# Trunk block: GDN and HGRN mixers, Strassen MLP and gated embedding

A Trainium2 kernel in Tile, and a series of changes to it. Each change is traced through the code, then its result is given.

The kernel takes 2048 tokens in four quarters of 512 through the mixers, an output projection, an MLP and a gated embedding. Each fp32 operand of the projections and the MLP is split into a rounded F32R part and its remainder, and each product of two such tiles is three matmuls summed in one PSUM bank. The output projection runs 32 blocks of eight weight tiles, eight blocks per quarter, and the MLP uses seven-product Strassen groups. TensorE runs in the order of the code; `mm` calls `tick` once every eight matmuls, and `tick` resumes the generators that `later` placed in `agenda`, which norm, load and split the operands of coming stages. Tile sets the semaphores, and the slots of each tag, taken in code order, bound how far loads and splits run ahead.

## The inputs

The reference program's inputs, by name, type and shape:

~~~text
x: float32 [1, 2048, 1024]
p: float32 [1, 1, 2048, 256]
pre_mix_norm: float32 [1, 1024]
w_in: float32 [1, 1024, 4104]
gdn_conv: float32 [1, 4, 1536]
gdn_a_log: float32 [1, 4]
gdn_dt_bias: float32 [1, 4]
gdn_norm: float32 [1, 128]
hgrn_lb_logits: float32 [1, 512]
hgrn_norm: float32 [1, 128]
w_out: float32 [1, 1024, 1024]
post_mix_norm: float32 [1, 1024]
pre_mlp_norm: float32 [1, 1024]
w_mlp_up: float32 [1, 1024, 4096]
w_mlp_down: float32 [1, 4096, 1024]
post_mlp_norm: float32 [1, 1024]
w_ple_proj: float32 [1, 256, 1024]
ple_norm: float32 [1, 1024]
w_ple_gate: float32 [1, 1024, 1024]
~~~

## The kernel

This version passes the check below. Parts that the changes do not touch are left out, as marked.

~~~python
from contextlib import ExitStack
from functools import partial
import numpy as np
import concourse.bass as bass
import concourse.tile as tile
from concourse import mybir
from concourse._compat import with_exitstack
F32 = mybir.dt.float32
F32R = mybir.dt.float32r
BF16 = mybir.dt.bfloat16
U32 = mybir.dt.uint32
AF = mybir.ActivationFunctionType
ALU = mybir.AluOpType
AX = mybir.AxisListType
PSUM = bass.MemoryType.PSUM
DRAM = bass.MemoryType.DRAM
P = 128
T = 2048
D = 1024
KD = D // P
QT = 512
NQ = T // QT
NC = QT // P
FF = 4096
PLE = 256
EPS = 1e-6
LEVELS = (1, 2, 4, 8, 16, 32, 64)
SB = 32
NB = P // SB
GR = P // (NC * NB)
GC = SB // GR
R_PREMIX, R_POSTMIX, R_PREMLP, R_POSTMLP, R_PLE = 0, 8, 16, 24, 32
R_GNORM, R_HNORM, R_LB, R_CONV = 40, 41, 42, 46
N_ROWS = R_CONV + 48
C_IDENT, C_NEG, C_UNIT, C_MASK = 0, 1, 3, 4
N_CONST = C_MASK + len(LEVELS)
OUT_STEPS = (1, 5) + tuple(range(7, 15)) + (15, 25)
MLP_STEPS = (1, 5) + tuple(range(7, 25, 2))
A_STEPS = ((3, 6, 7, 8, 9, 10, 12, 14) + tuple(range(16, 24)) + (24, 26, 28, 30, 32, 34, 36)
           + tuple(o for c in range(38, 50, 3) for o in (c, c + 1.5, c + 2))
           + (50, 52, 54, 56, 57, 58, 60, 61))
I_STEPS = (22,)
B_STEPS = (24, 26, 28, 30, 32, 34, 36, 38, 40, 42, 43, 44, 45, 46, 48, 50, 52, 53, 54, 56, 57)
A_AHEAD = (-8, -6)
A_LAST = (A_STEPS[:16] + (24, 25, 27, 28, 29, 30, 31) + tuple(range(32, 44))
          + (44, 46, 48, 49, 50, 51, 53, 54))
B_LAST = tuple(range(24, 38)) + (39, 41, 42, 43, 44, 46, 47)
LAST = 44
# ... lines 49 to 64 left out
def trunk(ctx, tc, x, xT, pT, vecs, w_in, w_ab, gdn_a_log, gdn_dt_bias, w_out, w_up, w_down,
          w_ple, w_gate, consts, out):
    nc = tc.nc
    V, S, G, PE = nc.vector, nc.scalar, nc.gpsimd, nc.tensor
    c0 = ctx.enter_context(tc.tile_pool(name="c0", bufs=1))
    ra = ctx.enter_context(tc.tile_pool(name="ra", bufs=10))
    wctx = ctx.enter_context(ExitStack())
    wp = wctx.enter_context(tc.tile_pool(name="wp", bufs=3, side="right"))
    st = ctx.enter_context(tc.tile_pool(name="st", bufs=2))
    cp = ctx.enter_context(tc.tile_pool(name="cp", bufs=1))
    ones = cp.tile([P, P], F32R, name="ones")
    sm = ctx.enter_context(tc.tile_pool(name="sm", bufs=3))
    sm.tile([P, 16], F32, tag="pad", name="pad", bufs=1)
    dr = ctx.enter_context(tc.tile_pool(name="dr", bufs=1, space=DRAM))
    pm = ctx.enter_context(tc.tile_pool(name="pm", bufs=2, space=PSUM))
    pp = ctx.enter_context(tc.tile_pool(name="pp", bufs=4, space=PSUM))
    ph = pp
    po = ctx.enter_context(tc.tile_pool(name="po", bufs=2, space=PSUM))
    def bank(name, pool=None):
        return (pool or pm).tile([P, QT], F32, tag="ps", name=name)
    def blk(c):
        return slice(c * P, (c + 1) * P)
    mixers = ctx.enter_context(ExitStack())
    cm = mixers.enter_context(tc.tile_pool(name="cm", bufs=1))
    cst = cm.tile([P, N_CONST, P], F32, name="cst")
    rows = cp.tile([N_ROWS, P], F32, name="rows")
    dec = c0.tile([4, 2], F32, name="dec")
# ... lines 92 to 95 left out
    cols = cp.tile([P, N_ROWS], F32, name="cols")
    ple_w = c0.tile([P, KD], F32, name="ple_w")
    def col(r):
        return cols[:, r : r + 1]
    lg = cols[:, R_LB : R_LB + 4]
    lb = c0.tile([P, 4], F32, name="lb")
    lb1 = c0.tile([P, 4], F32, name="lb1")
    ha = c0.tile([P, 4], F32, name="ha")
    hna = c0.tile([P, 4], F32, name="hna")
    hb = c0.tile([P, 4], F32, name="hb")
    nexpa = c0.tile([4, 1], F32, name="nexpa")
# ... lines 107 to 121 left out
    mhalf = c0.tile([P, NC], F32, name="mhalf")
    V.memset(mhalf, -0.5)
    one = cm.tile([P, P], F32, name="one")
    V.memset(one, 1.0)
    V.tensor_copy(ones, one)
    def rsqrt(v):
        G.tensor_tensor(v, v, mhalf, ALU.pow)
    def split(t, eng, raw):
        S.activation(t[:, 0], raw, AF.Copy)
        eng.tensor_tensor(t[:, 1], raw, t[:, 0], ALU.subtract)
    def weights(name, src, k=KD):
        w = wp.tile([P, 2, k, P], F32R, tag="whl", name=f"w_{name}")
        raw = wp.tile([P, k, P], F32, tag="raw", name=f"raw_{name}", bufs=2)
# ... lines 135 to 138 left out
    def keep(key, w):
        c = dr.tile([P, 2 * KD * P], F32, name=f"cache_{key}")
        nc.sync.dma_start(c, w.bitcast(F32).rearrange("p h k n -> p (h k n)"))
        cached[key] = c
    def reload(key, name):
        w = wp.tile([P, 2, KD, P], F32R, tag="whl", name=f"w_{name}")
        nc.sync.dma_start(w.bitcast(F32).rearrange("p h k n -> p (h k n)"), cached[key])
        return w
    def gemm(ps, terms):
        n = len(terms)
        for i, (a, b) in enumerate(terms):
            PE.matmul(ps, a, b, start=i == 0, stop=i == n - 1)
    def project(ps, w, xt):
        terms = []
        for k, xk in enumerate(xt):
            terms += [(w[:, 0, k, :], xk[:, 0, :]), (w[:, 0, k, :], xk[:, 1, :]), (w[:, 1, k, :], xk[:, 0, :])]
        gemm(ps, terms)
    def operand(pool, src, name, scale=None, rsb=None, raw=None, stage=None):
        if raw is None:
            raw = stage.tile([P, QT], F32, tag="ld", name=f"raw_{name}", bufs=2)
# ... lines 159 to 161 left out
        t = pool.tile([P, 2, QT], F32R, tag="ring", name=name)
        split(t, V, raw)
        return t
    def plain(t):
        return t[:, 1].bitcast(F32)
    def split_in_place(t):
        S.activation(t[:, 0], plain(t), AF.Copy)
        V.tensor_tensor(t[:, 1], plain(t), t[:, 0], ALU.subtract)
    def squares(acc, src, k, name, eng=V):
        if acc is None:
            acc = st.tile([P, QT], F32, tag="acc", name=f"acc_{name}", bufs=3)
            S.activation(acc, src, AF.Square)
        else:
            sq = st.tile([P, QT], F32, tag="sq", name=f"sq_{name}_{k}", bufs=1)
            S.activation(sq, src, AF.Square)
            eng.tensor_tensor(acc, acc, sq, ALU.add)
        return acc
    def spread(m, name):
        rd = dr.tile([1, QT], F32, name=f"rd_{name}")
        nc.sync.dma_start(rd.rearrange("o (p n) -> (o p) n", n=NC), m)
        return rd
    def spread_load(rd, name, pool=None, tag="rsb", bufs=2):
        rsb = (pool or st).tile([P, QT], F32, tag=tag, name=f"rsb_{name}", bufs=bufs)
        nc.sync.dma_start(rsb, rd.broadcast_to([P, QT]))
        return rsb
    def row_norm(acc, scale, eps, name):
        out = []
        for _ in norm_steps(acc, scale, eps, name, out.append):
            pass
        return out[0]
    def tok(q):
        return slice(q * QT, (q + 1) * QT)
    mixd = [[dr.tile([P, QT], F32, name=f"mixd{q}_{k}") for k in range(KD)] for q in range(NQ)]
    h1d = [[dr.tile([P, QT], F32, name=f"h1d{q}_{k}") for k in range(KD)] for q in range(NQ)]
    h2d = [[dr.tile([P, QT], F32, name=f"h2d{q}_{k}") for k in range(KD)] for q in range(NQ)]
    ed = [[dr.tile([P, QT], F32, name=f"ed{q}_{k}") for k in range(KD)] for q in range(NQ)]
    ple_r = [None] * NQ
    def norm_steps(acc, scale, eps, name, done, pool=None):
        hl = st.tile([P, 2, QT], F32R, tag="hl", name=f"hl_{name}", bufs=1)
# ... lines 201 to 207 left out
        sd = dr.tile([1, QT], F32, name=f"sd_{name}")
        nc.sync.dma_start(sd, row)
        yield
        m = sm.tile([P, NC], F32, tag="m", name=f"m_{name}")
# ... lines 212 to 216 left out
        rd = dr.tile([1, QT], F32, name=f"rd_{name}")
        nc.sync.dma_start(rd.rearrange("o (p n) -> (o p) n", n=NC), m)
        done(rd)
    def stage_ple(i, name):
        raw = wp.tile([P, KD, P], F32, tag="raw", name=f"raw_{name}", bufs=2)
        nc.sync.dma_start(raw.rearrange("p (d k) n -> p d k n", k=2),
                          w_ple[4 * i : 4 * i + 4].rearrange("d p k n -> p d k n"))
        def ready(eng):
            w = wp.tile([P, 2, KD, P], F32R, tag="whl", name=f"w_{name}")
# ... lines 226 to 230 left out
    def embed_tile(q, d, w, pt, accs, pool, bufs):
        ps = bank(f"mme_{q}_{d}")
        project(ps, w[:, :, 2 * (d % 4) : 2 * (d % 4) + 2], pt)
        e = pool.tile([P, QT], F32, tag="ld", name=f"e{q}_{d}", bufs=bufs)
        S.activation(e, ps, AF.Copy)
        accs[q] = squares(accs[q], ps, d, f"e{q}")
        return lambda: nc.sync.dma_start(ed[q][d], e)
    ctx.enter_context(tc.manual_schedule(engines={mybir.EngineType.PE}))
    x_r, xts, accs = {}, {0: []}, {0: None, 1: None}
    turn, second = [0], []
    def next_pool():
        turn[0] += 1
        return ra if (turn[0] - 1) % 28 < 10 else second[0]
    xin = {}
    def mix_operands(q):
        xin[q] = []
        for k in range(KD):
            t = next_pool().tile([P, 2, QT], F32R, tag="ring", name=f"mixT{q}_{k}")
            nc.sync.dma_start(plain(t), mixd[q][k])
            split_in_place(t)
            xin[q].append(t)
            yield
    order = [(q, d) for q in range(NQ) for d in range(KD)]
    staged_out, ready, rests, RAW, RESTS = {}, {}, {}, 3, 5
    def stage_out(j):
        if j < len(order) and (order[j][0] < RAW or order[j][1] < RESTS):
            raw = wp.tile([P, KD, P], F32, tag="raw", name=f"raw_out{j}", bufs=2)
            nc.sync.dma_start(raw, w_out[order[j][1]])
            staged_out[j] = raw
    def ready_out(j):
        if j >= len(order):
            return
        q, d = order[j]
        if j not in staged_out:
            ready[j] = reload(f"out{d}", f"out{j}")
            return
        w = ready[j] = wp.tile([P, 2, KD, P], F32R, tag="whl", name=f"w_out{j}")
        raw = staged_out.pop(j)
        if q < RAW:
            split(w, V, raw)
        else:
            nc.sync.dma_start(w[:, 1].bitcast(F32), rests[d])
            S.activation(w[:, 0], raw, AF.Copy)
        if q == 0 and d < RESTS:
            rests[d] = dr.tile([P, KD, P], F32, name=f"rest{d}")
            nc.sync.dma_start(rests[d], w[:, 1].bitcast(F32))
        elif q == 0:
            keep(f"out{d}", w)
    clock, agenda = [0], {}
    def tick():
        for gen in agenda.pop(clock[0], ()):
            next(gen, None)
        clock[0] += 1
    def half():
        for gen in agenda.pop(clock[0] - 0.5, ()):
            next(gen, None)
    with ExitStack() as ectx:
        es = ectx.enter_context(tc.tile_pool(name="es", bufs=1))
        with tc.manual_schedule(engines={mybir.EngineType.SP}):
            ple0 = stage_ple(0, "plea0")
            praw = [es.tile([P, 2, QT], F32, name=f"praw{q}") for q in range(2)]
            nc.sync.dma_start(praw[0], pT[:, tok(0)].rearrange("(k p) t -> p k t", p=P))
            rows4 = x[tok(0), :].rearrange("(p c) d -> p c d", c=NC)
            xs = es.tile([P, NC, D], F32, name="xs")
            for c in range(0, NC, 2):
# ... lines 296 to 302 left out
            xraw = es.tile([P, KD, QT], F32, name="xraw")
# ... lines 304 to 309 left out
            ss = c0.tile([P, NC], F32, tag="ss", name="ss_x0", bufs=2)
# ... lines 311 to 331 left out
    with mixers as mctx:
        mp = mctx.enter_context(tc.tile_pool(name="mp", bufs=1))
        m2 = mctx.enter_context(tc.tile_pool(name="m2", bufs=2))
        def flat(t):
            return t.rearrange("p a b -> p (a b)")
        def mt(name, tag, bufs=1, shape=(P, NC, P)):
            return mp.tile(list(shape), F32, tag=tag, name=name, bufs=bufs)
        hist = mp.tile([P, 12, 3], F32, name="hist")
        bound = mp.tile([P, 12, 3], F32, name="bound")
        V.memset(bound, 0.0)
        um = {lev: mp.tile([P, NC // 2, P], F32, name=f"um{lev}") for lev in (5, 6)}
        part = {lev: mp.tile([P, NC // 2, P], F32, name=f"part{lev}") for lev in (5, 6)}
        xt_full = mp.tile([P, NC, P], F32, name="xt_full")
# ... lines 345 to 347 left out
        for h in range(8):
            s0 = mp.tile([P, P], F32, tag=f"S{h}", name=f"S{h}_0", bufs=2)
            V.memset(s0, 0.0)
            state[h] = s0
        def x_scale(q):
            ss2 = sm.tile([P, 2, NC], F32, tag="ss2", name=f"ss2_x{q}")
            rows4 = x[tok(q), :].rearrange("(p c) d -> p c d", c=NC)
            halves, loaded = [(c, a) for c in range(NC) for a in range(2)], []
            for i in range(len(halves) + 1):
                if i < len(halves):
                    c, a = halves[i]
                    t = m2.tile([P, QT], F32, tag="ld", name=f"xs{q}_{c}_{a}", bufs=2)
# ... lines 360 to 366 left out
            ss = c0.tile([P, NC], F32, tag="ss", name=f"ss_x{q}", bufs=2)
# ... lines 368 to 372 left out
        def stage(name, src, k=KD):
            raw = wp.tile([P, k, P], F32, tag="raw", name=f"raw_{name}", bufs=2)
            nc.sync.dma_start(raw, src)
            def ready():
                w = wp.tile([P, 2, k, P], F32R, tag="whl", name=f"w_{name}")
                split(w, V, raw)
                return w
            return ready
        def decays(ps, q):
            gb = mt(f"gb_{q}", "gb", 1, (36, QT))
            sp = m2.tile([4, QT], F32, tag="tmp", name=f"sp_{q}")
            se = m2.tile([4, QT], F32, tag="th", name=f"se_{q}")
# ... lines 385 to 395 left out
            gd = dr.tile([4, QT], F32, name=f"gd{q}")
# ... lines 397 to 406 left out
            gcol = sm.tile([P, NC, 36], F32, tag="gcol", name=f"gcol_{q}", bufs=2)
# ... lines 408 to 410 left out
        def boundary():
            w = cols[:, R_CONV : R_CONV + 36].rearrange("p (t j) -> p t j", t=3)
            V.tensor_tensor(bound, hist, w[:, 0, :, None].broadcast_to([P, 12, 3]), ALU.mult)
            for tap, n in ((1, 2), (2, 1)):
                t = sm.tile([P, 12, n], F32, tag="bt", name=f"bt{tap}", bufs=1)
                V.tensor_tensor(t, hist[:, :, tap:], w[:, tap, :, None].broadcast_to([P, 12, n]), ALU.mult)
                V.tensor_tensor(bound[:, :, :n], bound[:, :, :n], t, ALU.add)
        def conv_silu(ps, j, name, tag, bufs, back):
            acc = m2.tile([P, QT], F32, tag="tmp", name=f"acc_{name}")
# ... lines 420 to 425 left out
            y = m2.tile([P, QT], F32, tag=tag, name=f"y_{name}", bufs=bufs)
# ... lines 427 to 434 left out
        def by_pair(t):
            return t.rearrange("p (n two) i -> p n two i", two=2)
        def odd_back(t):
            return t.rearrange("p (n two b i) -> p n two b i", two=2, b=NB, i=SB)[:, :, 1, ::-1]
        def odd(t):
            return t.rearrange("p (n two b i) -> p n two b i", two=2, b=NB, i=SB)[:, :, 1]
        def even(t):
            return t.rearrange("p (n two i) -> p n two i", two=2, i=P)[:, :, 0]
        def turned(src, name, pool=None):
            ps = bank(f"t_{name}", pool)
            for c in range(NC):
                PE.transpose(ps[:, blk(c)], src[:, blk(c)], ident)
            return ps
        def gate(ps, name):
            zt = m2.tile([P, QT], F32, tag="zt", name=f"zt_{name}", bufs=4)
            S.activation(zt, ps, AF.Silu)
            return zt
        def finish(q, h, pso, zt, extra, eps, n):
            og = st.tile([P, QT], F32, tag="late", name=f"og_{n}")
            sq = st.tile([P, QT], F32, tag="acc", name=f"osq_{n}", bufs=3)
# ... lines 455 to 467 left out
        def rows_of(g):
            return slice(g * SB, (g + 1) * SB)
        def gdn_mixer(q, h, live):
# ... lines 471 to 477 left out
            cd = sm.tile([P, NC], F32, tag="cd", name=f"cd_{n}")
            tail = sm.tile([P, NC], F32, tag="tail", name=f"tail_{n}")
# ... lines 480 to 490 left out
            ssk = sm.tile([P, NC], F32, tag="ssk", name=f"ssk_{n}")
            rk = sm.tile([P, NC], F32, tag="rk", name=f"rk_{n}")
            cc = sm.tile([P, NC], F32, tag="cc", name=f"cc_{n}")
            ncc = sm.tile([P, NC], F32, tag="ncc", name=f"ncc_{n}")
            inv = sm.tile([P, NC], F32, tag="inv", name=f"inv_{n}")
            psk = turned(kT, f"k{n}", pp)
            ktail = mt(f"kt_{n}", "ktail", 2)
            for c in range(NC):
                junk = m2.tile([P, P], BF16, tag="jk", name=f"jk_{n}_{c}")
# ... lines 500 to 513 left out
            q2 = m2.tile([P, QT], F32, tag="q2", name=f"q2_{n}")
# ... lines 515 to 537 left out
            ud = dr.tile([NC, NB, SB, SB], F32, name=f"ud_{n}")
# ... lines 539 to 567 left out
            xd = dr.tile([NC, NB, SB, SB], F32, name=f"xd_{n}")
# ... lines 569 to 578 left out
            def pairs(out, lhsT, rhs):
                for p in range(2):
                    PE.matmul(out[:, p], lhsT[:, p], rhs[:, p], start=True, stop=True)
            def two(t):
                return t.rearrange("p (n two) i -> p n (two i)", two=2)
            def pair_bank(name):
                return bank(f"{name}_{n}", pp)[:, : QT // 2].rearrange("p (a i) -> p a i", a=2)
# ... lines 586 to 614 left out
            for c in range(NC):
# ... lines 616 to 618 left out
                r = m2.tile([P, P], F32, tag="r", name=f"r_{n}_{c}", bufs=1)
# ... lines 620 to 623 left out
                w = m2.tile([P, P], F32, tag="w", name=f"w_{n}_{c}")
# ... lines 625 to 628 left out
                s2 = mp.tile([P, P], F32, tag=f"S{h}", name=f"S_{n}_{c}", bufs=2)
# ... lines 630 to 634 left out
            yield from finish(q, h, pso, live.pop("z"), q2, EPS * EPS * P, n)
        def side(t, n, s, late):
            h = n // 2
            return bass.AP(t.tensor, t.offset + (s if late else 0),
                           [list(t.ap[0]), [h - s if late else h + s, 2], [2 * s, h // (2 * s)], [1, s]])
        def side_of_chunks(t, s, late):
            return bass.AP(t.tensor, t.offset + (s if late else 0),
                           [list(t.ap[0]), [QT // 2 - s if late else QT // 2 + s, 2], [P, 2], [2 * s, P // (2 * s)], [1, s]])
        def fold(dst, src, func, scale=1.0):
            for odd in range(2):
                t = src.rearrange("p (n two t) -> p n two t", two=2, t=P)[:, :, odd]
                S.activation(dst[:, odd * QT // 2 : (odd + 1) * QT // 2].rearrange("p (n t) -> p n t", t=P),
                             t[:, :, ::-1] if odd else t, func, scale=scale)
        def hgrn_mixer(q, h, live):
# ... lines 649 to 657 left out
            def by_half(t, s):
                return t.rearrange("p (a n s) -> p a n s", a=2, s=s)
# ... lines 660 to 668 left out
            for lev, s in enumerate(LEVELS):
# ... lines 670 to 695 left out
                if 2 * s < P:
                    keys = m2.tile([P, QT // 2], F32, tag="keys", name=f"keys_{n}_{lev}")
# ... lines 698 to 712 left out
            for c in range(NC):
# ... lines 714 to 718 left out
                s2 = mp.tile([P, P], F32, tag=f"S{4 + h}", name=f"S_{n}_{c}", bufs=2)
# ... lines 720 to 725 left out
        def to_k(ps, q, h, g, b):
            g["k"] = conv_silu(ps, 4 + h, f"kg{q}_{h}", "kT", 2, True)
        def to_q(ps, q, h, g, b):
            g["q"] = conv_silu(ps, h, f"qg{q}_{h}", "qT", 2, False)
        def to_v(ps, q, h, g, b):
            g["v"] = conv_silu(ps, 8 + h, f"vg{q}_{h}", "vT", 1, True)
        def to_z(ps, q, h, g, b):
            g["z"] = gate(ps, f"zg{q}_{h}")
        def to_f(ps, q, h, g, b):
            n = f"h{q}_{h}"
            th = m2.tile([P, QT], F32, tag="th", name=f"th_{n}")
            fold(th, ps, AF.Tanh, 0.5)
            f = m2.tile([P, QT], F32, tag="f", name=f"f_{n}", bufs=1)
            qk = m2.tile([P, 2, QT], F32, tag="qk", name=f"qk_{n}")
# ... lines 740 to 742 left out
        def to_i(ps, q, h, g, b):
            iT = m2.tile([P, QT], F32, tag="tmp", name=f"iT_h{q}_{h}")
            fold(iT, ps, AF.Copy)
            b["i"] = iT
        def turn_i(q, h, b):
            n = f"h{q}_{h}"
            v = m2.tile([P, NC, P], F32, tag="v", name=f"v_{n}", bufs=2)
# ... lines 750 to 752 left out
        def to_hq(ps, q, h, g, b):
            fold(b["qk"][:, 0], ps, AF.Silu)
        def to_hg(ps, q, h, g, b):
            b["z"] = gate(ps, f"gh{q}_{h}")
        KINDS = ((4, to_k), (0, to_q), (8, to_v), (12, to_z), (16, to_f), (20, to_i), (24, to_hq), (28, to_hg))
        decay = {}
        works = []
        def at(t, gen, offsets):
            for o in offsets:
                agenda.setdefault(t + o, []).append(gen)
        def call(t, fn):
            def once():
                fn()
                yield
            at(t, once(), (0,))
        STEPS = SPT = 3
# ... lines 769 to 783 left out
        def stage_work(j):
            if j < len(works) and works[j][3] == 0:
                staged[j] = stage(works[j][0], works[j][2])
        def split_work(j):
            if j < len(works):
                split_w[j] = staged.pop(j)() if j in staged else reload(works[j][1], works[j][0])
        def keep_work(j):
            if works[j][3] == 0:
                keep(works[j][1], split_w[j])
        def load_x(q):
            rsb = spread_load(x_r[q], f"x{q}", m2, "rsx", 1)
            raws = {}
            def load(k):
                raws[k] = m2.tile([P, QT], F32, tag="ld", name=f"raw_xt{q}_{k}", bufs=2)
                nc.sync.dma_start(raws[k], xT[blk(k), tok(q)])
            def scale(k):
                V.scalar_tensor_tensor(raws[k], raws[k], col(R_PREMIX + k), rsb, ALU.mult, ALU.mult)
            def ready(k):
                t = ra.tile([P, 2, QT], F32R, tag="ring", name=f"xt{q}_{k}")
                split(t, V, raws.pop(k))
                xts[q].append(t)
# ... lines 805 to 808 left out
            for k in (2, 4):
                t = wp.tile([P, 2, QT], F32, tag="raw", name=f"raw_xt{q}_{k}", bufs=2)
# ... lines 811 to 825 left out
        def down_sums(g):
            a = [wp.tile([P, 2, QT], F32, tag="raw", name=f"wd{g}_{i}", bufs=2) for i in range(2)]
# ... lines 828 to 837 left out
            for i, names in enumerate((("2", "3"), ("4", "1"))):
                c = dr.tile([P, 2 * QT], F32, name=f"sumd{g}_{i}")
# ... lines 840 to 921 left out
    second.append(ctx.enter_context(tc.tile_pool(name="rb", bufs=18, reuse_waits="tile")))
    f2 = ctx.enter_context(tc.tile_pool(name="f2", bufs=1, reuse_waits="tile"))
    octx = ctx.enter_context(ExitStack())
    tp = octx.enter_context(tc.tile_pool(name="tp", bufs=2, reuse_waits="tile"))
    beat = [0]
    def later(gen, offsets):
        for o in offsets:
            agenda.setdefault(clock[0] + o, []).append(gen)
    def mm(ps, a, b, start, stop):
        if beat[0] % 8 == 0:
            tick()
        beat[0] += 1
        PE.matmul(ps, a, b, start=start, stop=stop)
    def product(ps, w, xt, start=True, stop=True):
        terms = []
        for wk, xk in zip(w, xt):
            terms += [(wk[0], xk[:, 0, :]), (wk[0], xk[:, 1, :]), (wk[1], xk[:, 0, :])]
        n = len(terms)
        for i, (a, b) in enumerate(terms):
            mm(ps, a, b, start and i == 0, stop and i == n - 1)
    def columns(*tiles):
        return [(t[:, 0, k, :], t[:, 1, k, :]) for t in tiles for k in range(t.shape[2])]
    def ytile(name):
        return f2.tile([P, QT], F32, tag="y", name=name, bufs=16)
    def late(src, name):
        t = st.tile([P, QT], F32, tag="late", name=name)
        nc.sync.dma_start(t, src)
        return t
    h1_r = [None] * NQ
    def rstd_steps(acc, scale, eps, name, done, pool=None, home=None, wait=False):
        hl = st.tile([P, 2, QT], F32R, tag="hl", name=f"hl_{name}", bufs=1)
        split(hl, V, acc)
        yield
        ps = bank(f"nrm_{name}", pool or pp)
        PE.matmul(ps, ones, hl[:, 0, :], start=True, stop=False)
        PE.matmul(ps, ones, hl[:, 1, :], start=False, stop=True)
        r = home() if home else st.tile([P, QT], F32, tag="rsb", name=f"r_{name}", bufs=2)
        t = st.tile([P, QT], F32, tag="sq", name=f"rr_{name}", bufs=1)
        V.tensor_scalar(acc, ps, scale, eps, ALU.mult, ALU.add)
        S.activation(r, acc, AF.Ln)
        S.activation(r, r, AF.Exp, scale=-0.5)
        S.activation(t, r, AF.Square)
        V.tensor_tensor(t, t, acc, ALU.mult)
        V.tensor_scalar(t, t, -0.5, 1.5, ALU.mult, ALU.add)
        V.tensor_tensor(r, r, t, ALU.mult)
        if wait:
            yield
        done(r)
    def row_of(rows, q):
        def store(r):
            rows[q] = dr.tile([1, QT], F32, name=f"row{len(kept_rows)}")
            kept_rows.append(rows[q])
            nc.sync.dma_start(rows[q], r[0:1, :])
        return store
    kept_rows = []
    def residual(q, y_of, rsb, skip, gain, dst, name, sums=None):
        xk = late(skip(0), f"x{name}{q}_0")
        y = y_of(0)
        total, put = None, None
        for d in range(KD):
            yield
            if put:
                nc.sync.dma_start(*put)
            if d + 1 < KD:
                nxt, ynxt = late(skip(d + 1), f"x{name}{q}_{d + 1}"), y_of(d + 1)
            V.scalar_tensor_tensor(y, y, col(gain + d), rsb, ALU.mult, ALU.mult)
            V.tensor_tensor(y, y, xk, ALU.add)
            put = dst[d], y
            if sums is not None:
                total = squares(total, y, d, f"{sums}{q}")
            xk, y = nxt, ynxt
        yield
        nc.sync.dma_start(*put)
        return total
    def normed(q, ys, acc, skip, gain, dst, name, sums=None, pool=None):
        rd = []
        yield from rstd_steps(acc, 1.0 / D, EPS, f"{name}{q}", rd.append, pool)
        total = yield from residual(q, lambda d: ys[d], rd[0], skip, gain, dst, name, sums)
        if sums is not None:
            yield from rstd_steps(total, 1.0 / D, EPS, f"{sums}{q}", partial(h1_r.__setitem__, q), pool,
                                  lambda: tp.tile([P, QT], F32, tag="rsn", name=f"rn{q}"))
    o_r = {}
    def passed(q):
        rsb = spread_load(o_r[q], f"po{q}")
        def y_of(d):
            y = ytile(f"yp{q}_{d}")
            nc.sync.dma_start(y, yod[q][d])
            return y
        total = yield from residual(q, y_of, rsb, lambda d: xT[blk(d), tok(q)], R_POSTMIX, h1d[q], "p", "h")
        yield from rstd_steps(total, 1.0 / D, EPS, f"h{q}", row_of(h1_r, q), po, wait=True)
    def summed(q):
        total, y = None, late(yod[q][0], f"ys{q}_0")
        for d in range(KD):
            yield
            nxt = late(yod[q][d + 1], f"ys{q}_{d + 1}") if d + 1 < KD else None
            total = squares(total, y, d, f"o{q}")
            y = nxt
        yield
        yield from rstd_steps(total, 1.0 / D, EPS, f"o{q}", row_of(o_r, q), po, wait=True)
    yod = {q: [dr.tile([P, QT], F32, name=f"yod{q}_{d}") for d in range(KD)] for q in (2, 3)}
    def run(gen):
        for _ in gen:
            pass
    tops = {}
    def moving(half, n, k, raw):
        x = next_pool().tile([P, 2, QT], F32R, tag="ring", name=f"t{n}_{half}_{k}")
        split(x, V, raw)
        tops[half][n].append(x)
    def start_operands(half):
        tops[half] = {n: [] for n in ("11", "3", "1", "2", "21", "4", "22")}
    first_b = {}
    def early_operands():
        start_operands(0)
        for k in range(KD // 2):
            for n, kk in (("11", k), ("21", k + KD // 2)):
                b = first_b[kk] = ytile(f"be_{kk}")
                nc.sync.dma_start(b, h1d[0][kk])
                V.scalar_tensor_tensor(b, b, col(R_PREMLP + kk), h1_r[0], ALU.mult, ALU.mult)
                moving(0, n, k, b)
                yield
    def up_operands(half, rsb):
        qs = (2 * half, 2 * half + 1)
        early = half in tops
        if not early:
            start_operands(half)
        for k in range(KD // 2):
            n = f"{half}_{k}"
            b11, b21, b12, b22, t3, t2, t4 = (once(lambda i=i: ytile(f"b{i}_{n}")) for i in range(7))
            if early:
                b11, b21 = (lambda k=k: first_b[k]), (lambda k=k: first_b[k + KD // 2])
            for b, s, kk in ((b12, 1, k), (b22, 1, k + KD // 2), (b11, 0, k), (b21, 0, k + KD // 2)):
                if early and s == 0:
                    continue
                nc.sync.dma_start(b(), h1d[qs[s]][kk])
                V.scalar_tensor_tensor(b(), b(), col(R_PREMLP + kk), rsb[s], ALU.mult, ALU.mult)
            yield
            if not early:
                moving(half, "11", k, b11())
            V.tensor_tensor(t3(), b22(), b12(), ALU.subtract)
            V.tensor_tensor(b12(), b12(), b11(), ALU.subtract)
            yield
            moving(half, "3", k, t3())
            moving(half, "1", k, b12())
            yield
            V.tensor_tensor(t2(), b22(), b12(), ALU.subtract)
            moving(half, "2", k, t2())
            if not early:
                moving(half, "21", k, b21())
            yield
            V.tensor_tensor(t4(), b21(), t2(), ALU.subtract)
            moving(half, "4", k, t4())
            moving(half, "22", k, b22())
            yield
    def once(make):
        kept = []
        def get():
            if not kept:
                kept.append(make())
            return kept[0]
        return get
    prep, x = None, {}
    def u_block(n, t, raw):
        x[n] = t
        split(t.rearrange("p h k n -> p h (k n)"), V, raw)
    def two_blocks(*them):
        w = wp.tile([P, 2, KD, P], F32R, tag="whl", name=f"w_u{them[0][0]}")
        halves = [w[:, :, : KD // 2], w[:, :, KD // 2 :]]
        for t, it in zip(halves, them):
            if it:
                u_block(it[0], t, it[1])
        return halves[1]
    for j, (q, d) in enumerate(order):
        if d == 0:
            ys, acc = [], None
            if q < 2:
                later(mix_operands(q + 1), range(2, 18, 2))
            if q == 1:
                later(mix_operands(3), range(17, 25))
        ready_out(j + 2)
        stage_out(j + 3)
        if j == len(order) - 5:
            u_raw = [wp.tile([P, 2, QT], F32, tag="raw", name=f"u_raw{i}", bufs=2) for i in range(2)]
            a1, a2 = w_up[0], w_up[FF // P // 2]
            for t, i, src in ((u_raw[0], 0, a1[:, : KD // 2]), (u_raw[1], 1, a1[:, KD // 2 :]),
                              (u_raw[0], 1, a2[:, : KD // 2]), (u_raw[1], 0, a2[:, KD // 2 :])):
                nc.sync.dma_start(t[:, i].rearrange("p (k n) -> p k n", n=P), src)
        if j == len(order) - 2:
            two_blocks(("11", u_raw[0][:, 0]), ("12", u_raw[1][:, 1]))
        if j == len(order) - 1:
            (a11, a21), (s1, s4) = ((t[:, 0], t[:, 1]) for t in u_raw)
            b22 = two_blocks(("22", s1), None)
            V.tensor_tensor(s1, s1, a21, ALU.add)
            V.tensor_tensor(a21, a11, a21, ALU.subtract)
            u_block("3", b22, a21)
        if (q, d) == (2, 1):
            early = early_operands()
            later(early, range(11, 11 + KD))
        if prep is None and h1_r[1] is not None:
            run(early)
            prep = up_operands(0, h1_r)
            later(prep, range(0, 24, 1))
        if j in held:
            ps = held.pop(j)
        else:
            ps = bank(f"mmo_{q}_{d}", pp)
            product(ps, columns(ready.pop(j)), xin[q])
        y = ytile(f"yo{q}_{d}") if q < 2 else tp.tile([P, QT], F32, tag="stg", name=f"yo{q}_{d}")
        S.activation(y, ps, AF.Copy)
        if q < 2:
            acc = squares(acc, ps, d, f"o{q}")
        else:
            nc.sync.dma_start(yod[q][d], y)
        ys.append(y)
        if d == KD - 1 and q < 2:
            later(normed(q, ys, acc, lambda d, q=q: xT[blk(d), tok(q)], R_POSTMIX, h1d[q], "o", "h"), OUT_STEPS)
    b2 = two_blocks(("1", s1), None)
    V.tensor_tensor(a11, s1, a11, ALU.subtract)
    u_block("2", b2, a11)
    V.tensor_tensor(s4, s4, a11, ALU.subtract)
    u_block("4", wp.tile([P, 2, KD // 2, P], F32R, tag="raw", name="w_u4", bufs=2), s4)
    run(prep)
# ... lines 1143 to 1145 left out
    def block(name):
        return bp[0].tile([P, 2, KD // 2, P], F32R, tag="blk", name=name)
    NG = FF // P // 2
    def up_weights(half, g, x, ahead=False):
        n = f"{half}_{g}"
        kh = KD // 2
        a1, a2 = w_up[g], w_up[g + NG]
        a = {}
        for k, src in (("11", a1[:, :kh]), ("21", a2[:, :kh]), ("22", a2[:, kh:]), ("12", a1[:, kh:])):
            a[k] = ytile(f"a{k}_{n}")
            nc.sync.dma_start(a[k].rearrange("p (k n) -> p k n", n=P), src)
        yield
        def to(k, raw):
            x[k] = block(f"wu{k}_{n}")
            split(x[k].rearrange("p h k n -> p h (k n)"), V, raw)
        if ahead:
            s1, s2, s4 = (ytile(f"s{i}_{n}") for i in (1, 2, 4))
            V.tensor_tensor(s1, a["21"], a["22"], ALU.add)
            V.tensor_tensor(a["21"], a["11"], a["21"], ALU.subtract)
            V.tensor_tensor(s2, s1, a["11"], ALU.subtract)
            V.tensor_tensor(s4, a["12"], s2, ALU.subtract)
            yield
            for k, t in (("11", a["11"]), ("12", a["12"]), ("2", s2), ("3", a["21"]), ("22", a["22"]), ("1", s1),
                         ("4", s4)):
                to(k, t)
            return
        to("11", a["11"])
        s1 = ytile(f"s1_{n}")
        V.tensor_tensor(s1, a["21"], a["22"], ALU.add)
        V.tensor_tensor(a["21"], a["11"], a["21"], ALU.subtract)
        yield
        to("12", a["12"])
        s2 = ytile(f"s2_{n}")
        V.tensor_tensor(s2, s1, a["11"], ALU.subtract)
        yield
        to("2", s2)
        yield
        to("3", a["21"])
        yield
        to("22", a["22"])
        s4 = ytile(f"s4_{n}")
        V.tensor_tensor(s4, a["12"], s2, ALU.subtract)
        yield
        to("1", s1)
        to("4", s4)
    STRASSEN_DOWN = True
    hidd = {}
    def keep_hidden(half, g, n, t):
        hidd[half, n, g] = dr.tile([P, QT], F32, name=f"hid{n}_{half}_{g}")
        nc.sync.dma_start(hidd[half, n, g], t)
    def down_quadrant(i, j, g):
        return w_down[blk(g + NG * j), i * D // 2 : (i + 1) * D // 2]
# ... lines 1198 to 1212 left out
    stored = []
    def up(half, g, x, between, together=False):
        n = f"{half}_{g}"
        t = tops[half]
        c = {}
        def add(new, old, ps):
            if old != new:
                c[new] = ytile(f"u{new}_{n}")
            V.tensor_tensor(c[new], c[old], ps, ALU.add)
        pools = (pp, pp, pm, po, pp, pp, pm, po)
        seven = (("11", "11"), ("12", "21"), ("2", "2"), ("3", "3"), ("22", "4"), ("1", "1"), ("4", "22"))
        for i, (w, m) in enumerate(seven):
            for gen in between.get(i, ()):
                next(gen, None)
            if i == 2 and stored:
                next(stored.pop(0), None)
            if i in (3, 6):
                k = "11" if i == 3 else "21"
                keep_hidden(half, g, k, c[k])
            if together and i == 2:
                rest = seven[2:]
                sums = [bank(f"u{w}_{n}", pool) for (w, m), pool in zip(rest, pools[2:])]
                for k in range(KD // 2):
                    for ps, (w, m) in zip(sums, rest):
                        product(ps, columns(x[w])[k : k + 1], t[m][k : k + 1], k == 0, k == KD // 2 - 1)
            if together and i >= 2:
                ps = sums[i - 2]
            else:
                ps = bank(f"u{w}_{n}", pools[i])
                product(ps, columns(x[w]), t[m])
            if i == 0:
                c["u"] = ytile(f"u_{n}")
                S.activation(c["u"], ps, AF.Copy)
            elif i == 1:
                add("11", "u", ps)
            elif i == 2:
                add("u", "u", ps)
            elif i == 3:
                add("22", "u", ps)
            elif i == 4:
                add("21", "22", ps)
            elif i == 5:
                add("22", "22", ps)
                add("u", "u", ps)
            else:
                add("u", "u", ps)
                c["12"] = c["u"]
            for k in {1: ("11",), 4: ("21",), 5: ("22",), 6: ("12",)}.get(i, ()):
                S.activation(c[k], c[k], AF.Relu)
                S.activation(c[k], c[k], AF.Square)
        gen = hidden(half, g, c)
        next(gen)
        stored.append(gen)
    if STRASSEN_DOWN:
        DOWN = (("11", "11"), ("12", "21"), ("2", "2"), ("3", "3"), ("22", "4"), ("1", "1"), ("4", "22"))
    else:
        DOWN = (("11", "11"), ("12", "21"), ("21", "11"), ("22", "21"), ("11", "12"), ("12", "22"), ("21", "12"),
                ("22", "22"))
    ND = len(DOWN) * NG
    LOOK = 3
    ring = {}
    def down_pair(half, j):
# ... lines 1275 to 1278 left out
        a = bp[0].tile([P, 2, QT], F32R, tag="blk", name=f"da_{half}_{j}")
# ... lines 1280 to 1286 left out
        b = bp[0].tile([P, 2, QT], F32R, tag="blk", name=f"db_{half}_{j}")
# ... lines 1288 to 1291 left out
    def down_pairs(half):
        for j in range(LOOK):
            down_pair(half, j)
            yield
    def down(half, between):
# ... lines 1297 to 1299 left out
        def close(s, tiles):
            for d, t in enumerate(tiles):
                acc[s] = squares(acc[s], t, f"{len(y)}_{d}", f"y{qs[s]}", G)
        def end(s, pool):
            ys = y["11"] + y["21"] if s == 0 else y["12"] + y["22"]
            later(normed(qs[s], ys, acc[s], lambda d, q=qs[s]: h1d[q][d], R_POSTMLP, h2d[qs[s]], "y", pool=pool),
                  MLP_STEPS)
        def copies(ps, n):
            y[n] = [ytile(f"y{n}_{half}_{d}") for d in range(4)]
            for t, b in zip(y[n], ps):
                S.activation(t, b, AF.Copy)
        def sums(ps, n, m):
            new = y[m] if n == m else [ytile(f"y{n}_{half}_{d}") for d in range(4)]
            for t, u, b in zip(new, y[m], ps):
# ... lines 1314 to 1362 left out
    def gate_operands(q):
        xin[q] = []
        for k in range(KD):
            t = next_pool().tile([P, 2, QT], F32R, tag="ring", name=f"h2T{q}_{k}")
            nc.sync.dma_start(plain(t), h2d[q][k])
            split_in_place(t)
            xin[q].append(t)
            yield
    gated = {}
    def gate_weights(half, d):
        if d >= KD:
            half, d = half + 1, d - KD
        if half > 1:
            return
        gated[half, d] = []
        for k in range(2):
            raw = ytile(f"rg_{half}_{d}_{k}")
            nc.sync.dma_start(raw.rearrange("p (k n) -> p k n", n=P), w_gate[d][:, k * KD // 2 : (k + 1) * KD // 2])
            t = block(f"wg_{half}_{d}_{k}")
            split(t.rearrange("p h k n -> p h (k n)"), V, raw)
            gated[half, d].append(t)
    def first_gates():
        for d in range(2):
            gate_weights(0, d)
            yield
    nxt = {}
    gen = up_weights(0, 1, nxt, True)
    next(gen)
    up(0, 0, x, {2: [gen]}, True)
    wctx.close()
    bp.append(ctx.enter_context(tc.tile_pool(name="bp", bufs=10, side="right", reuse_waits="tile")))
    run(gen)
    x = nxt
    for half in range(2):
        for g in range(NG):
            if half == 0 and g == 0:
                continue
            between = {}
            if g + 1 < NG:
                nxt = {}
                gen = up_weights(half, g + 1, nxt)
                between = {i: [gen] for i in range(7)}
            else:
                pairs = down_pairs(half)
                between = {i: [pairs] for i in (2, 4, 6)}
            if half == 0 and g in (2, 6):
                later(summed((g + 2) // 4 + 1), list(range(2, 20, 2)) + [20, 24, 28])
            if half == 0 and g in (5, 9):
                later(passed((g + 3) // 4), list(range(2, 38, 4)) + [40, 46, 50])
            up(half, g, x, between)
            x = nxt
        if half == 0:
            x, nxt = {}, {}
            gen = up_weights(1, 0, x)
            between = {i: [gen] for i in range(1, 8)}
            ops = up_operands(1, [spread_load(h1_r[q], f"n{q}") for q in (2, 3)])
            for i in range(ND - 4, ND - 67, -3):
                between.setdefault(i, []).append(ops)
        else:
            gen = first_gates()
            between = {i: [gen] for i in (3, 1)}
            ops = [gate_operands(0), gate_operands(1)]
            for n, o in enumerate(ops):
                for i in range(56 - 8 * n, 56 - 8 * n - 9, -1):
                    between.setdefault(i, []).append(o)
        down(half, between)
        for v in between.values():
            for gen in v:
                run(gen)
        assert not stored
    def embedded(q, d, rsb):
        t = bp[0].tile([P, 2, QT], F32, tag="blk", name=f"eg{q}_{d}")
# ... lines 1435 to 1476 left out
def tiles(w):
    k, n = w.shape
    return w.reshape(k // P, P, n // P, P).transpose(2, 1, 0, 3)
def kernel(x, p, pre_mix_norm, w_in, gdn_conv, gdn_a_log, gdn_dt_bias, gdn_norm, hgrn_lb_logits,
# ... lines 1481 to 1501 left out
    for name, v in given:
        v = np.ascontiguousarray(v)
        arrays[f"in_{name}_dram"] = v
        args.append(nc.dram_tensor(f"in_{name}_dram", v.shape, mybir.dt.from_np(v.dtype),
                                   kind="ExternalInput").ap())
    args.append(nc.dram_tensor("out_0_dram", (D, T), F32, kind="ExternalOutput").ap())
# ... lines 1508 to 1512 left out
~~~

## The check

Each version is built for the chip and then run in the instruction-level simulator with its race detector on. The run must end, and the outputs must be finite and agree with the reference within bounds. A version can fail by a data race (a PSUM bank conflict among them), a semaphore race, a deadlock, NaN or inf, wrong values, a read of memory that it has not written, or a refusal by the build. The simulator fills memory that was never written with NaN and refuses most reads of bytes that still belong to an earlier tile. Tile gives a tile its slot at its first write; tiles of one tag take their slots in the order in which the code first writes them, while other ready work may be reordered; a deadlock over slots is found when the kernel is built.

## Change 1, to the kernel above

~~~diff
--- before.py
+++ after.py
@@ -251,9 +251,9 @@
             xin[q].append(t)
             yield
     order = [(q, d) for q in range(NQ) for d in range(KD)]
-    staged_out, ready, rests, RAW, RESTS = {}, {}, {}, 3, 5
+    staged_out, ready, rests, RAW = {}, {}, {}, 3
     def stage_out(j):
-        if j < len(order) and (order[j][0] < RAW or order[j][1] < RESTS):
+        if j < len(order):
             raw = wp.tile([P, KD, P], F32, tag="raw", name=f"raw_out{j}", bufs=2)
             nc.sync.dma_start(raw, w_out[order[j][1]])
             staged_out[j] = raw
@@ -271,11 +271,9 @@
         else:
             nc.sync.dma_start(w[:, 1].bitcast(F32), rests[d])
             S.activation(w[:, 0], raw, AF.Copy)
-        if q == 0 and d < RESTS:
+        if order[j][0] == 0:
             rests[d] = dr.tile([P, KD, P], F32, name=f"rest{d}")
             nc.sync.dma_start(rests[d], w[:, 1].bitcast(F32))
-        elif q == 0:
-            keep(f"out{d}", w)
     clock, agenda = [0], {}
     def tick():
         for gen in agenda.pop(clock[0], ()):
~~~

The change drops `RESTS`, so every output-projection weight is staged raw through `stage_out` and its low part is kept in `rests[d]` for the last quarter. Two things are to be checked: whether each `raw_out` tile staged around the `u_raw` loads gets one of the two `raw` slots without a circular wait, and whether every `rests[d]` is written before its read back.

Tag `raw` of `wp` has two slots, taken in code order. At j = 27 `stage_out(30)` writes `raw_out30`, then `u_raw0` and `u_raw1` are loaded and come to hold both slots. At j = 28 `stage_out(31)` asks for `raw_out31`. `u_raw0` stays live past the loop, because its part `a11` is read by `u_block("2", b2, a11)`. `u_raw1` stays live too: its part `s4` is split into `w_u4`, itself a `raw` tile behind `raw_out31`.

`b2` is half of `w_u1`, in tag `whl` with three slots. The tiles before it are `w_out31` (j = 29), `w_u11` (j = 30) and `w_u22` (j = 31). The last two wait for `up(0, 0, ...)`, so `w_u1` needs the slot of `w_out31`. Block 31's product releases that slot, but it reads `w[:, 0]`, copied from `raw_out31`. The circle is `raw_out31`, `u_raw0`, `w_u1`, `w_out31`, `raw_out31`.

`rests[d]` is written in `ready_out` at quarter 0 for every `d` and read 24 blocks later, so that place holds. The slots cannot be given out.

Verdict: it deadlocks.

Result: the version deadlocked.

~~~text
DeadlockException: Deadlock detected!
Tile raw_out31_13640 (needed by I-13641, InstDMACopy from kernel.py::258) is waiting for a slot of tag 'raw' of pool 'wp' (bufs=2); all of that tag's slots are held by u_raw0_13589, u_raw1_13590.
Tile t2_0_2_13707 (needed by I-13708, InstActivation from kernel.py::130) is waiting for a slot of tag 'ring' of pool 'rb' (bufs=18); all of that tag's slots are held by mixT3_0_12919, mixT3_1_12942, mixT3_2_12954, mixT3_3_12966, t11_0_3_13386, t1_0_0_13518, t1_0_1_13610, t1_0_2_13694, t21_0_3_13409, t22_0_0_13556, t22_0_1_13648, t2_0_0_13540, t2_0_1_13623, t3_0_0_13515, t3_0_1_13607, t3_0_2_13691, t4_0_0_13553, t4_0_1_13645.
[cut]
~~~

## Change 2, to the kernel above

~~~diff
--- before.py
+++ after.py
@@ -1386,9 +1386,9 @@
             gate_weights(0, d)
             yield
     nxt = {}
-    gen = up_weights(0, 1, nxt, True)
+    gen = up_weights(0, 1, nxt)
     next(gen)
-    up(0, 0, x, {2: [gen]}, True)
+    up(0, 0, x, {}, True)
     wctx.close()
     bp.append(ctx.enter_context(tc.tile_pool(name="bp", bufs=10, side="right", reuse_waits="tile")))
     run(gen)
~~~

The change prepares the second group's up-projection weights with the ordinary `up_weights` path and no longer steps that generator inside the first `up` call. Two things are to be checked: whether no `block` call of `up_weights` runs before `bp` holds its pool, and whether the `y` slots suffice when its four loaded tiles stay live through `up(0, 0, x, {}, True)`.

`up_weights` reaches its first `yield` after four `ytile` loads, above `def to`, which makes its only `block` calls. `next(gen)` stops there. `up(0, 0, x, {}, True)` gets an empty `between`, `stored` is still empty, and the generator was never passed to `later`, so nothing resumes it inside `up`. `run(gen)` stands after `bp.append(...)`. Its seven blocks, `11`, `12`, `2`, `3`, `22`, `1` and `4`, fit the ten `blk` slots, and they are the seven keys the next `up` reads.

Tag `y` has 16 slots. The tiles of `up_operands` are all traced by `run(prep)`, and their splits go to `ring` tiles that wait only for projection products earlier in TensorE's order. After them come the four loads, then `u`, `u11`, `u22` and `u21` from `up`; `add` makes no tile when `old` equals `new`. That is eight live tiles. `s1`, `s2` and `s4` follow in `run(gen)`, which makes eleven, not counting any that `hidden`, left out here, takes. `up` therefore never waits for the suspended generator, and its last matmuls free the `wp` space for the blocks.

Verdict: it passes the check.

Result: the version passed the check.

## Change 3, to the kernel above

~~~diff
--- before.py
+++ after.py
@@ -1115,7 +1115,7 @@
             u_block("3", b22, a21)
         if (q, d) == (2, 1):
             early = early_operands()
-            later(early, range(11, 11 + KD))
+            later(early, range(KD))
         if prep is None and h1_r[1] is not None:
             run(early)
             prep = up_operands(0, h1_r)
~~~

The change starts `early_operands` eleven ticks sooner, at the clock of block (2, 1) itself. Two things are to be checked: whether `h1_r[0]` and the `h1d[0]` tiles are set by the tick at which the first step uses them, and whether the `be_` tiles and `ring` operands find slots that earlier `yo` and `xin` tiles release without waiting on later work.

A projection block is 24 matmuls, hence three ticks, and quarter 1 is 24 ticks. Call the clock after block 15 C. `normed` of quarter 0 was scheduled at C-24: its eleventh step, offset 15, issues the last store to `h1d[0]`, and its twelfth, offset 25, sets `h1_r[0]` at C+1, inside block 16. Block (2, 1) begins at clock C+3, and that is the first step of `early_operands`. Scale and tiles are both set by then, and Tile orders the loads behind the stores.

The 16 `y` slots hold `yo0_` and `yo1_` tiles; quarters 2 and 3 write their `y` to `tp`. The eight `be_` tiles take the `yo0_` slots, freed by the `h1d[0]` stores. `next_pool` cycles over 10 + 18 = 28 `ring` slots. `mix_operands(3)` ends at offset 24, C, so its tiles still come first. The eight operands stand 28 places after `mixT0_4` to `mixT1_3`, whose last matmuls lie in quarters 0 and 1. TensorE runs those before block 16, so no wait points at later work.

Verdict: it passes the check.

Result: the version passed the check.

## Change 4, to the kernel above

~~~diff
--- before.py
+++ after.py
@@ -1127,13 +1127,14 @@
             product(ps, columns(ready.pop(j)), xin[q])
         y = ytile(f"yo{q}_{d}") if q < 2 else tp.tile([P, QT], F32, tag="stg", name=f"yo{q}_{d}")
         S.activation(y, ps, AF.Copy)
-        if q < 2:
-            acc = squares(acc, ps, d, f"o{q}")
-        else:
+        acc = squares(acc, ps, d, f"o{q}")
+        ys.append(y)
+        if q >= 2:
             nc.sync.dma_start(yod[q][d], y)
-        ys.append(y)
         if d == KD - 1 and q < 2:
             later(normed(q, ys, acc, lambda d, q=q: xT[blk(d), tok(q)], R_POSTMIX, h1d[q], "o", "h"), OUT_STEPS)
+        elif d == KD - 1:
+            later(rstd_steps(acc, 1.0 / D, EPS, f"o{q}", row_of(o_r, q), po, wait=True), OUT_STEPS[:2] + (9,))
     b2 = two_blocks(("1", s1), None)
     V.tensor_tensor(a11, s1, a11, ALU.subtract)
     u_block("2", b2, a11)
~~~

The change accumulates squares for the last two quarters while projecting and schedules `rstd_steps` to store `o_r[q]`, with `summed` still in place. Two things are to be checked: whether the single `hl` slot is done with `hl_h1` before `hl_o2` is written, and whether the `po` bank of `nrm_o3` is separate from the sums `up` holds open with `together`.

`normed` of quarter 1 is scheduled after block 15 at clock C. It writes `hl_h1` in its eleventh step, C+15, and reads it with the `nrm_h1` matmuls in its twelfth, C+25. Quarter 2 lasts 24 ticks, so `rstd_steps` for `o2` starts at C+24+1, the same tick. `agenda` keeps its generators in the order of the `later` calls, so the `nrm_h1` matmuls are traced before `hl_o2` is written. TensorE's matmuls for `nrm_o2` come four ticks later, so the single slot passes on without a circle.

After block 31 the steps fall at +1, +5 and +9 inside `up(0, 0, ...)`. The first two products are 24 matmuls, three ticks, so +5 lies where `together` holds five sums open. `pools[2:]` gives them `pm`, `po`, `pp`, `pp`, `pm`: one `po` bank of two. `nrm_o3` takes the other, since `nrm_o2` was read out a quarter earlier. The Trainium skill's page on PSUM says a group's first matmul clears the written bits of its own bank only, so the open sums keep theirs.

Verdict: it passes the check.

Result: the version passed the check.

## Change 5, on top of change 4

~~~diff
--- before.py
+++ after.py
@@ -251,31 +251,22 @@
             xin[q].append(t)
             yield
     order = [(q, d) for q in range(NQ) for d in range(KD)]
-    staged_out, ready, rests, RAW, RESTS = {}, {}, {}, 3, 5
+    staged_out, ready, RAW = {}, {}, 3
     def stage_out(j):
-        if j < len(order) and (order[j][0] < RAW or order[j][1] < RESTS):
+        if j < len(order) and order[j][0] < RAW:
             raw = wp.tile([P, KD, P], F32, tag="raw", name=f"raw_out{j}", bufs=2)
             nc.sync.dma_start(raw, w_out[order[j][1]])
             staged_out[j] = raw
     def ready_out(j):
         if j >= len(order):
             return
-        q, d = order[j]
         if j not in staged_out:
-            ready[j] = reload(f"out{d}", f"out{j}")
+            ready[j] = reload(f"out{order[j][1]}", f"out{j}")
             return
-        w = ready[j] = wp.tile([P, 2, KD, P], F32R, tag="whl", name=f"w_out{j}")
-        raw = staged_out.pop(j)
-        if q < RAW:
-            split(w, V, raw)
-        else:
-            nc.sync.dma_start(w[:, 1].bitcast(F32), rests[d])
-            S.activation(w[:, 0], raw, AF.Copy)
-        if q == 0 and d < RESTS:
-            rests[d] = dr.tile([P, KD, P], F32, name=f"rest{d}")
-            nc.sync.dma_start(rests[d], w[:, 1].bitcast(F32))
-        elif q == 0:
-            keep(f"out{d}", w)
+        ready[j] = wp.tile([P, 2, KD, P], F32R, tag="whl", name=f"w_out{j}")
+        split(ready[j], V, staged_out.pop(j))
+        if order[j][0] == 0:
+            keep(f"out{order[j][1]}", ready[j])
     clock, agenda = [0], {}
     def tick():
         for gen in agenda.pop(clock[0], ()):
@@ -1029,6 +1020,14 @@
         tops[half][n].append(x)
     def start_operands(half):
         tops[half] = {n: [] for n in ("11", "3", "1", "2", "21", "4", "22")}
+    x_ahead = []
+    def load_skip():
+        for d in range(KD):
+            x_ahead.append(ytile(f"xa_{d}"))
+            nc.sync.dma_start(x_ahead[d], xT[blk(d), tok(1)])
+            yield
+    def ready_x(src, name):
+        return x_ahead.pop(0)
     first_b = {}
     def early_operands():
         start_operands(0)
@@ -1115,7 +1114,7 @@
             u_block("3", b22, a21)
         if (q, d) == (2, 1):
             early = early_operands()
-            later(early, range(11, 11 + KD))
+            later(early, range(KD))
         if prep is None and h1_r[1] is not None:
             run(early)
             prep = up_operands(0, h1_r)
@@ -1147,7 +1146,7 @@
     def block(name):
         return bp[0].tile([P, 2, KD // 2, P], F32R, tag="blk", name=name)
     NG = FF // P // 2
-    def up_weights(half, g, x, ahead=False):
+    def up_weights(half, g, x):
         n = f"{half}_{g}"
         kh = KD // 2
         a1, a2 = w_up[g], w_up[g + NG]
@@ -1159,17 +1158,6 @@
         def to(k, raw):
             x[k] = block(f"wu{k}_{n}")
             split(x[k].rearrange("p h k n -> p h (k n)"), V, raw)
-        if ahead:
-            s1, s2, s4 = (ytile(f"s{i}_{n}") for i in (1, 2, 4))
-            V.tensor_tensor(s1, a["21"], a["22"], ALU.add)
-            V.tensor_tensor(a["21"], a["11"], a["21"], ALU.subtract)
-            V.tensor_tensor(s2, s1, a["11"], ALU.subtract)
-            V.tensor_tensor(s4, a["12"], s2, ALU.subtract)
-            yield
-            for k, t in (("11", a["11"]), ("12", a["12"]), ("2", s2), ("3", a["21"]), ("22", a["22"]), ("1", s1),
-                         ("4", s4)):
-                to(k, t)
-            return
         to("11", a["11"])
         s1 = ytile(f"s1_{n}")
         V.tensor_tensor(s1, a["21"], a["22"], ALU.add)
@@ -1387,9 +1375,9 @@
             gate_weights(0, d)
             yield
     nxt = {}
-    gen = up_weights(0, 1, nxt, True)
+    gen = up_weights(0, 1, nxt)
     next(gen)
-    up(0, 0, x, {2: [gen]}, True)
+    up(0, 0, x, {}, True)
     wctx.close()
     bp.append(ctx.enter_context(tc.tile_pool(name="bp", bufs=10, side="right", reuse_waits="tile")))
     run(gen)
@@ -1406,10 +1394,10 @@
             else:
                 pairs = down_pairs(half)
                 between = {i: [pairs] for i in (2, 4, 6)}
-            if half == 0 and g in (2, 6):
-                later(summed((g + 2) // 4 + 1), list(range(2, 20, 2)) + [20, 24, 28])
-            if half == 0 and g in (5, 9):
-                later(passed((g + 3) // 4), list(range(2, 38, 4)) + [40, 46, 50])
+            if half == 0 and g == 1:
+                later(passed(2), list(range(2, 38, 4)) + [40, 46, 50])
+            if half == 0 and g == 6:
+                later(passed(3), list(range(2, 38, 4)) + [40, 46, 50])
             up(half, g, x, between)
             x = nxt
         if half == 0:
~~~

The change replaces `rests` with `keep` and `reload`, drops the `summed` calls and the `ahead` path, moves `early_operands` and `passed` earlier, and adds an uncalled `load_skip`. Two things are to be checked: whether `o_r[q]` and `h1_r[0]` are set before `passed(q)` and `early_operands` read them, and whether each last-quarter `reload` finds a `cached` copy already written.

In the version it starts from, `rstd_steps` is scheduled after blocks 23 and 31 at offsets 1, 5 and 9, and the third step runs `done(r)`, which sets `o_r[q]`. For quarter 2 that falls inside quarter 3, before `passed(2)` is queued at g = 1. For quarter 3 it falls in `up(0, 0, ...)`, whose 84 matmuls give more than nine ticks; `passed(3)` is queued at g = 6. Without `summed`, both rows are still set.

Quarter 0's `normed` sets `h1_r[0]` at offset 25. Quarter 1 takes 24 ticks, so this is the second tick of block 16. `early_operands` first runs with the first tick of block 17, two ticks later.

`stage_out` now stages only quarters below `RAW`, so `ready_out` reaches `reload` for blocks 24 to 31 alone. Each quarter-0 call splits its staged raw tile and then runs `keep` under `out{d}`, for every `d`. The matching read comes 24 blocks later with the same key and the same `p (h k n)` layout. Tile orders its load behind the store to that DRAM tile.

Verdict: it passes the check.

Result: the version passed the check.
